# A change to a kernel

A Trainium2 kernel in Tile. Each change is traced through the code before it is run; then its result is given, and at the end why.

## The inputs

From the reference program:

~~~python
D_MODEL = 1024
BATCH = 1
SEQ = 1024
DEPTH = 1
CHUNK = 64
PLE_DIM = 256
N_MIXERS = 3
LN_EPS = 1e-5
DEEPNORM_ALPHA = (2 * DEPTH) ** 0.25
DEEPNORM_BETA = (8 * DEPTH) ** -0.25
A_HEADS = 4
A_DK = D_MODEL // 8
A_DV = D_MODEL // 4
A_CONV = 4
B_HEADS = 4
B_DK = D_MODEL // 8
B_DV = D_MODEL // 4
B_RANK = 16
B_TAU = 16.0
C_EXPAND = 128
C_HEADS = D_MODEL // C_EXPAND
C_DV = D_MODEL // C_HEADS
N_EXPERTS = 16
N_GROUPS = 4
EXPERTS_PER_GROUP = N_EXPERTS // N_GROUPS
TOP_K = 2
D_EXPERT = D_MODEL // 2
N_A = (DEPTH + N_MIXERS - 1) // N_MIXERS
N_B = (DEPTH + N_MIXERS - 2) // N_MIXERS
N_C = DEPTH // N_MIXERS
A_PROJ = 2 * A_HEADS * A_DK + 2 * A_HEADS * A_DV + 2 * A_HEADS
B_PROJ = 2 * B_HEADS * B_DK + 2 * B_HEADS * B_DV + B_RANK
C_PROJ = 2 * C_HEADS * C_EXPAND + 2 * C_HEADS * C_DV
kernel_name = 'hybrid_mlstm_gla_hgrn2_moe_trunk'
~~~

The reference program's inputs, by name, type and shape:

~~~text
x: float32 [1, 1024, 1024]
p: float32 [1, 1, 1024, 256]
ln1_g: float32 [1, 1024]
ln1_b: float32 [1, 1024]
ln2_g: float32 [1, 1024]
ln2_b: float32 [1, 1024]
mlstm_w_in: float32 [1, 1024, 3080]
mlstm_conv: float32 [1, 4, 1024]
mlstm_gate_b: float32 [1, 8]
mlstm_norm_g: float32 [1, 1024]
mlstm_w_out: float32 [1, 1024, 1024]
gla_w_in: float32 [0, 1024, 3088]
gla_w_a2: float32 [0, 16, 512]
gla_b_a: float32 [0, 512]
gla_norm_g: float32 [0, 1024]
gla_w_out: float32 [0, 1024, 1024]
hgrn_w_in: float32 [0, 1024, 4096]
hgrn_lb: float32 [1, 1024]
hgrn_norm_g: float32 [0, 1024]
hgrn_w_out: float32 [0, 1024, 1024]
router_w: float32 [1024, 16]
router_b: float32 [16]
exp_w_gate: float32 [1, 16, 1024, 512]
exp_w_up: float32 [1, 16, 1024, 512]
exp_w_down: float32 [1, 16, 512, 1024]
ple_w_proj: float32 [1, 256, 1024]
ple_w_gate: float32 [1, 1024, 1024]
~~~

## The kernel

This version passes the check below. Parts that the changes do not touch are left out, as marked.

~~~python
import math
from contextlib import ExitStack
import numpy as np
import concourse.bacc as bacc
import concourse.bass as bass
import concourse.tile as tile
from concourse import mybir
from concourse.bass_utils import run_bass_kernel_spmd
F32 = mybir.dt.float32
F32R = mybir.dt.float32r
BF = mybir.dt.bfloat16
I32 = mybir.dt.int32
AF = mybir.ActivationFunctionType
ALU = mybir.AluOpType
AX = mybir.AxisListType
PSUM = bass.MemoryType.PSUM
DRAM = bass.MemoryType.DRAM
T = 1024
D = 1024
NT = T // 128
ND = D // 128
H = 4
DK = 128
DV = 256
NE = 16
# ... lines 26 to 31 left out
BIG = 1.0e38
NMINI = 9
OVER = 128 * NE + 64 * NMINI
NOVER = 16
ORDER = [r for p in zip(range(NMINI), range(NMINI, NE)) for r in p] + list(range(NE - NMINI, NMINI))
POOL_SHARE = 4
def trunk(ctx, tc, io, out):
    nc = tc.nc
    V, S, G, PE, SP = nc.vector, nc.scalar, nc.gpsimd, nc.tensor, nc.sync
    def pool(name, bufs=1, **kw):
# ... lines 42 to 44 left out
    def split(hi, lo, src, eng=None):
        S.activation(hi, src, AF.Copy)
        (eng or V).tensor_tensor(lo, src, f32(hi), op=ALU.subtract)
    def product(ps, terms, start=True, stop=True):
        n = len(terms)
        for i, (a, b) in enumerate(terms):
            PE.matmul(ps, a, b, start=start and i == 0, stop=stop and i == n - 1)
    const = ctx.enter_context(pool("const"))
    dram = ctx.enter_context(tc.tile_pool(name="dram", bufs=1, space=DRAM))
    num_d = dram.tile([NT, 128, H, DV], F32, name="num_d")
    sig_d = dram.tile([NT, 128, H, DV], F32, name="sig_d")
    row_d = dram.tile([2, H, T], F32, name="row_d")
    x1_d = dram.tile([T, D], F32, name="x1_d")
    y_d = dram.tile([OVER + 128 * NOVER, D], F32, name="y_d")
    cm = const.tile([128, 3, 128], F32, name="cm")
    ident, tri, mpos = cm[:, 0], cm[:, 1], cm[:, 2]
    identr = const.tile([128, 128], F32R, name="identr")
    onec = const.tile([128, 4], F32, name="onec")
    epsc = const.tile([128, 1], F32, name="epsc")
    SPC = const.tile([128, H, NT, 4], F32, name="spc")
    den, ssq, hs, flo = (SPC[:, :, :, i] for i in range(4))
    rt = const
    slot = rt.tile([128, 2, NT], I32, name="slot")
    wtk = rt.tile([128, 2, NT], F32, name="wtk")
    val = rt.tile([128, NE, NT], F32, name="val")
    slf = rt.tile([128, 2, NT], F32, name="slf")
    rid = rt.tile([128, NE], I32, name="rid")
    trips = rt.tile([128, 1], I32, name="trips")
    obase = rt.tile([128, NE], F32, name="obase")
    oend = rt.tile([128, NE], F32, name="oend")
    c16 = rt.tile([128, 2, NE], F32, name="c16")
    io16, io16r = c16[:, 0], c16[:, 1]
    slots1 = rt.tile([128, 192], BF, name="slots1")
    tokid = rt.tile([128, NT, 2], BF, name="tokid")
    pcol = rt.tile([128, 1], F32, name="pcol")
    trb = rt.tile([128, 2, 128], BF, name="trb")
# ... lines 81 to 88 stand in the diff
        S.dma_start(c16, io["c16"].to_broadcast([128, 2, NE]))
        S.dma_start(pcol, io["pcol"])
        S.dma_start(s192, io["s192"].to_broadcast([128, 192]))
        S.dma_start(tk0, io["tokid"])
        S.dma_start(rb, io["rb"].to_broadcast([128, NE]))
# ... lines 94 to 100 stand in the diff
        wpool = pa.enter_context(pool("wA"))
        pmm = pa.enter_context(pool("pmm", bufs=3, space=PSUM))
        pr = ExitStack()
        rp = pr.enter_context(pool("rec", bufs=2, side="right"))
# ... lines 105 to 111 stand in the diff
        XL = [xpool.tile([128, ND, 512], F32R, name=f"xl{i}") for i in range(2)]
        def load_x(half, k2):
            raw = rp.tile([128, T], F32, name="xr", tag="qk", bufs=4)
            SP.dma_start(raw, io["xt"][half, k2])
            for k in (2 * k2, 2 * k2 + 1):
                split(XH[half][:, k], XL[half][:, k], raw[:, 512 * (k % 2):512 * (k % 2) + 512])
        def load_w(src, n):
            raw = wpool.tile([128, 1056], F32, name="wr", tag="wr", bufs=3)[:, :n]
            SP.dma_start(raw, src)
            hi = wpool.tile([128, 1056], F32R, name="wh", tag="wh", bufs=4)[:, :n]
            lo = wpool.tile([128, 1056], F32R, name="wl", tag="wl", bufs=4)[:, :n]
            split(hi, lo, raw)
            return hi, lo
        QK = {}
        def qk_units(*us, first=False):
            w, z = {}, {}
            for u in us:
                w[u] = [p.rearrange("p (k c) -> p k c", k=ND) for p in load_w(io["wqk"][u], ND * 128)]
                z[u] = rp.tile([128, T + 3], F32, name="z")
                G.memset(z[u][:, 0:3], 0.0)
            for half in range(2):
                ps = {u: pmm.tile([128, 512], F32, name="mm") for u in us}
                for k in range(ND):
                    if first and k % 2 == 0:
                        load_x(half, k // 2)
                    for u in us:
                        wh, wl = w[u]
                        product(ps[u], [(wh[:, k], XH[half][:, k]), (wh[:, k], XL[half][:, k]),
                                        (wl[:, k], XH[half][:, k])], k == 0, k == ND - 1)
                for u in us:
                    S.activation(z[u][:, 3 + 512 * half:515 + 512 * half], ps[u], AF.Copy)
            for u in us:
                a = rp.tile([128, T], F32, name="qk", tag="qk", bufs=4)
# ... lines 145 to 153 left out
        def vo_product(ps, w, t):
            half, o = divmod(t, 4)
            for k in range(ND):
                wh, wl = w[k // 4]
                xh = XH[half][:, k, 128 * o:128 * o + 128]
                xl = XL[half][:, k, 128 * o:128 * o + 128]
# ... lines 160 to 162 left out
        zg = rp.tile([128, NT, 2 * H], F32, name="zg", bufs=1)
        def v_unit(h):
            n = 264 if h == 0 else 256
            w = vo_weights(io["wv0"] if h == 0 else io["wv"][h - 1], n)
            for t in range(NT):
                ps = pmm.tile([128, 512], F32, name="mm")
                vo_product(ps[:, :n], w, t)
                vh = rp.tile([128, 258], F32R, name="vh", bufs=9)
                vl = rp.tile([128, 258], F32R, name="vl", bufs=9)
                split(vh[:, :256], vl[:, :256], ps[:, :256])
                G.tensor_copy(vh[:, 256:258], onec[:, 0:2])
                G.tensor_copy(vl[:, 256:258], onec[:, 1:3])
# ... lines 175 to 186 left out
        g4 = lambda name: rp.tile([128, NT, H], F32, name=name, bufs=1)
        li, lf, nlf, acol, bcol, wks = (g4(n) for n in ("li", "lf", "nlf", "acol", "bcol", "wks"))
        bc = rp.tile([128, H, 3, NT], F32, name="bc", bufs=1)
        decay = rp.tile([128, H, NT], F32, name="decay", bufs=1)
        def gates():
            V.tensor_tensor(zg, zg, gbias[:, None, :].to_broadcast([128, NT, 2 * H]), op=ALU.add)
# ... lines 193 to 196 left out
            S.activation(ex, ex, AF.Exp)
            S.activation(ex, ex, AF.Ln, bias=1.0)
            V.tensor_scalar(lf, fg, 0.0, None, op0=ALU.min)
            V.tensor_tensor(lf, lf, ex, op=ALU.subtract)
            V.tensor_scalar(nlf, lf, -1.0, None, op0=ALU.mult)
            M = rp.tile([128, NT, 128], F32, name="M", tag="wt", bufs=2)[:H]
            mm = rp.tile([H, 3, NT], F32, name="mrow", bufs=1)
            mx = rp.tile([H, NT + 1], F32, name="mst", bufs=1)
            V.memset(mx[:, 0:1], 0.0)
            pt = psm.tile([128, 128], F32, name="sm")
            for c in range(NT):
                PE.matmul(pt[:H, c:c + 1], lf[:, c], onec[:, 0:1], start=True, stop=True)
            V.tensor_copy(mm[:, 1], pt[:H, :NT])
            br = [pmm.tile([128, 512], F32, name="mm") for _ in range(2)]
            for c in range(NT):
                o = br[c // 4][:H, 128 * (c % 4):128 * (c % 4) + 128]
                PE.matmul(o, li[:, c], ident, start=True, stop=False)
                PE.matmul(o, nlf[:, c], tri, start=False, stop=True)
            for c in range(NT):
                brow = rp.tile([H, 128], F32, name="brow")
                V.tensor_copy(brow, br[c // 4][:H, 128 * (c % 4):128 * (c % 4) + 128])
                V.tensor_tensor_scan(M[:, c], brow, brow, mx[:, c:c + 1], op0=ALU.max, op1=ALU.max)
                V.tensor_tensor(mx[:, c + 1:c + 2], M[:, c, 127:128], mm[:, 1, c:c + 1], op=ALU.add)
            V.tensor_copy(mm[:, 0], mx[:, :NT])
            V.tensor_copy(mm[:, 2], M[:, :, 127])
            SP.dma_start(row_d[0], M.rearrange("h c j -> h (c j)"))
            wi = rp.tile([128, NT, 128], F32, name="wi", tag="wt", bufs=2)[:H]
            V.tensor_tensor(wi, mm[:, 0, :, None].to_broadcast([H, NT, 128]), M, op=ALU.subtract)
            S.activation(wi, wi, AF.Exp)
            SP.dma_start(row_d[1], wi.rearrange("h c j -> h (c j)"))
            pb = psm.tile([128, 128], F32, name="sm")
            for h in range(H):
                PE.matmul(pb[:, 24 * h:24 * h + 24], sel[:, h], mm.rearrange("h a c -> h (a c)"),
                          start=True, stop=True)
            V.tensor_copy(bc.rearrange("p h a c -> p (h a c)"), pb[:, :24 * H])
            pa_ = psm.tile([128, 128], F32, name="sm")
            PE.matmul(pa_[:, :NT * H], tri, lf.rearrange("p c h -> p (c h)"), start=True, stop=True)
            V.tensor_copy(acol.rearrange("p c h -> p (c h)"), pa_[:, :NT * H])
            V.tensor_tensor(bcol, li, acol, op=ALU.subtract)
            pm = psm.tile([128, 128], F32, name="sm")
            for c in range(NT):
                PE.transpose(pm[:, H * c:H * c + H], M[:, c], ident[:H, :H])
            V.tensor_tensor(flo.rearrange("p h c -> p c h"), acol,
                            pm[:, :NT * H].rearrange("p (c h) -> p c h", c=NT), op=ALU.add)
            S.activation(flo, flo, AF.Exp, scale=-1.0)
            V.tensor_tensor(wks, bcol, bc[:, :, 2].rearrange("p h c -> p c h"), op=ALU.subtract)
            S.activation(wks, wks, AF.Exp)
            V.tensor_scalar(wks, wks, KSCALE, None, op0=ALU.mult)
            V.tensor_tensor(decay, bc[:, :, 0], bc[:, :, 2], op=ALU.subtract)
            S.activation(decay, decay, AF.Exp)
# ... lines 247 to 253 stand in the diff
                V.scalar_tensor_tensor(wt[:, c], mb[:, c], bcol[:, c, h:h + 1], mpos,
                                       op0=ALU.subtract, op1=ALU.max)
            S.activation(wt, wt, AF.Exp, scale=-1.0)
            q, kk = QK[2 * h], QK[2 * h + 1]
            C = CH = CL = None
            small = lambda name: rp.tile([128, 128], F32R, name=name)
            for c in range(NT):
                cs = slice(128 * c, 128 * c + 128)
                qh, ql, kh, kl = small("qh"), small("ql"), small("kh"), small("kl")
                split(qh, ql, q[:, cs])
                split(kh, kl, kk[:, cs], G)
                st = psm.tile([128, 128], F32, name="sm")
                product(st, [(kh, qh), (kh, ql), (kl, qh)])
                P = rp.tile([128, 128], F32, name="P")
                V.scalar_tensor_tensor(P, st, KSCALE, wt[:, c], op0=ALU.mult, op1=ALU.mult)
                ph, pl = small("ph"), small("pl")
                split(ph, pl, P)
                vh, vl = VH[h, c], VL[h, c]
                nu = pnu.tile([128, 258], F32, name="nu")
                if c:
                    qs = rp.tile([128, 128], F32, name="qs")
                    G.tensor_tensor(qs, q[:, cs], wb[:, c], op=ALU.mult)
                    sh, sl = small("sh"), small("sl")
                    split(sh, sl, qs, G)
                    product(nu, [(sh, CH), (sh, CL), (sl, CH)], True, False)
                product(nu, [(ph, vh), (ph, vl), (pl, vh)], c == 0, True)
                nb = rp.tile([128, 256], F32, name="nb", bufs=3)
                S.activation(nb, nu[:, :256], AF.Copy)
                SP.dma_start(num_d[c, :, h], nb)
                sq = rp.tile([128, 256], F32, name="sq", bufs=1)
# ... lines 284 to 287 left out
                kn = psm.tile([128, 128], F32, name="sm")
                PE.transpose(kn, kk[:, cs], ident)
                uh, ul = small("uh"), small("ul")
                sc = wks[:, c, h:h + 1]
                S.activation(uh, kn, AF.Copy, scale=sc)
                V.scalar_tensor_tensor(ul, kn, sc, f32(uh), op0=ALU.mult, op1=ALU.subtract)
                U = puu.tile([128, 258], F32, name="U")
                product(U, [(uh, vh), (uh, vl), (ul, vh)])
                Cn = rp.tile([128, 258], F32, name="C")
# ... lines 297 to 301 left out
                CH = rp.tile([128, 258], F32R, name="CH")
                CL = rp.tile([128, 258], F32R, name="CL")
# ... lines 304 to 306 left out
        S.dma_start(gbias, io["gbias"].to_broadcast([128, 2 * H]))
        S.dma_start(sel, io["sel"])
# ... lines 309 to 317 left out
        for h in range(H):
            rec(h)
            if h == 1:
                zt = rp.tile([128, T], F32, name="zt", tag="mb", bufs=1)
                G.memset(zt, 0.0)
# ... lines 323 to 343 left out
        V.tensor_tensor(rd, rd, flo, op=ALU.max)
        V.reciprocal(rd, rd)
        V.tensor_tensor(tmp, rd, rd, op=ALU.mult)
        V.tensor_tensor(tmp, tmp, ssq, op=ALU.mult)
        S.activation(tmp, tmp, AF.Sqrt, bias=epsc, scale=1.0 / DV)
        V.reciprocal(tmp, tmp)
        V.tensor_tensor(hs, rd, tmp, op=ALU.mult)
        WH, WL = [], []
        def load_wout(k):
            raw = wpool.tile([128, 1056], F32, name="wr", tag="wr", bufs=3)[:, :D]
            SP.dma_start(raw, io["wout"][:, k])
            wh = wo.tile([128, D], F32R, name=f"woh{k}")
            wl = wo.tile([128, D], F32R, name=f"wol{k}")
            S.activation(wh, raw, AF.Copy, scale=ng[:, k:k + 1])
            V.scalar_tensor_tensor(wl, raw, ng[:, k:k + 1], f32(wh), op0=ALU.mult, op1=ALU.subtract)
            WH.append(wh)
            WL.append(wl)
# ... lines 361 to 365 left out
        def transposed(p, hi, lo, tagbase):
            res = []
            for i, src in enumerate((hi, lo)):
                dst = p.tile([128, ND, 128], F32R, name=f"{tagbase}{i}")
                for half in range(2):
                    pt = ptr.tile([128, 4, 128], F32R, name="tr")
                    for k in range(4):
                        kk = 4 * half + k
                        PE.transpose(pt[:, k], src[:, 128 * kk:128 * kk + 128], identr)
                    if i == 0:
                        S.activation(dst[:, 4 * half:4 * half + 4], f32(pt), AF.Copy)
                    else:
                        V.tensor_copy(dst[:, 4 * half:4 * half + 4], f32(pt))
                res.append(dst)
            return res
        def mixed(t):
# ... lines 382 to 390 left out
            split(yh, yl, nm.rearrange("p h e -> p (h e)"), G)
# ... lines 392 to 394 left out
    with ExitStack() as pb_:
# ... lines 396 to 403 left out
        S.dma_start(g1, io["ln1_g"].to_broadcast([128, D]))
        S.dma_start(b1, io["ln1_b"].to_broadcast([128, D]))
# ... lines 406 to 416 left out
        def norm1(t, z):
            xr = op.tile([128, D], F32, name="xres")
            SP.dma_start(xr, io["x"][128 * t:128 * t + 128])
            bs = op.tile([128, 2, 6], F32, name="bs")
            for n in range(2):
                ns = slice(512 * n, 512 * n + 512)
                V.scalar_tensor_tensor(z[:, ns], xr[:, ns], ALPHA, PSZ[t, n], op0=ALU.mult, op1=ALU.add)
                V.bn_stats(bs[:, n], z[:, ns])
            mv = op.tile([128, 4], F32, name="mv")
            V.bn_aggr(mv[:, 0:2], bs)
            S.activation(mv[:, 2:3], mv[:, 1:2], AF.Sqrt, bias=epsc)
            V.reciprocal(mv[:, 2:3], mv[:, 2:3])
            V.scalar_tensor_tensor(mv[:, 3:4], mv[:, 0:1], -1.0, mv[:, 2:3], op0=ALU.mult, op1=ALU.mult)
            S.activation(z, z, AF.Identity, bias=mv[:, 3:4], scale=mv[:, 2:3])
            V.tensor_tensor(z, z, g1, op=ALU.mult)
            V.tensor_tensor(z, z, b1, op=ALU.add)
            SP.dma_start(x1_d[128 * t:128 * t + 128], z)
            xh = op.tile([128, D], F32R, name="xh2")
            xl = op.tile([128, D], F32R, name="xl2")
            split(xh, xl, z, G)
            return xh, xl
        def logits(t, x):
            xth, xtl = transposed(op, *x, "xt")
            pl = prt.tile([128, 512], F32, name="pl")
            for k in range(ND):
                product(pl[:32, :128], [(RW[:, k].rearrange("p a e -> p (a e)"), xth[:, k]),
                                        (RZ[:, k].rearrange("p a e -> p (a e)"), xtl[:, k])],
                        k == 0, k == ND - 1)
            lt = op.tile([32, 128], F32, name="lt")
# ... lines 446 to 451 stand in the diff
            for n in range(2):
                ps = pmm.tile([128, 512], F32, name="mm")
                PSZ[t, n] = ps
                project(t, yt, ps, n)
                if n == 0 and t + 1 < NT:
                    ytn = mixed(t + 1)
            yt = ytn
            z = op.tile([128, D], F32, name="zres")
# ... lines 460 to 467 stand in the diff
        pm_ = ExitStack()
        mp = pm_.enter_context(pool("moe", bufs=2, side="right", reuse_waits="tile"))
        pmm = pe_.enter_context(pool("pmm3", bufs=4, space=PSUM, reuse_waits="tile"))
        ptr = pe_.enter_context(pool("ptr3", bufs=3, space=PSUM, reuse_waits="tile"))
        pix = pe_.enter_context(pool("pix3", bufs=1, space=PSUM, reuse_waits="tile"))
        pieces = [0]
        def new_piece():
            return (wp.tile([128, 2048], F32R, name="whi"), wp.tile([128, 2048], F32R, name="wlo"))
        def split_piece(raw, shape, into=None, eng=None):
            hi, lo = into or new_piece()
            pieces[0] += 1
            split(hi, lo, raw, eng or (G if pieces[0] % POOL_SHARE == 0 else V))
            a, b = shape
            return (hi.rearrange("p (a b) -> p a b", a=a), lo.rearrange("p (a b) -> p a b", a=a))
        def load_part(fetch, m, into=(None, None), eng=None):
            res = []
# ... lines 484 to 490 stand in the diff
            for c in range(NT):
                PE.matmul(pi[:width, :2], e[:, c], tokid[:, c], start=c == 0, stop=c == NT - 1)
            idx = mp.tile([128, 1], I32, name="idx", bufs=4)
            idf = mp.tile([128, 2], F32, name="idf", bufs=4)
            V.tensor_copy(idf[:width], pi[:width, :2])
            V.tensor_tensor(idx[:width], idf[:width, 0:1], idf[:width, 1:2], op=ALU.add)
            return idx
        def gather_x(idx, n):
            xg = mp.tile([128, D], F32, name="xg", tag="xg")
            G.indirect_dma_start(out=xg[:n], out_offset=None, in_=x1_d,
                                 in_offset=bass.IndirectOffsetOnAxis(ap=idx[:n, :1], axis=0))
            xh = mp.tile([128, D], F32R, name="xh", bufs=1)
            xl = mp.tile([128, D], F32R, name="xl", bufs=1)
            split(xh[:n], xl[:n], xg[:n])
            return xh, xl
        def tr_full(hi, lo, nk, name):
            res = []
            for i, src in enumerate((hi, lo)):
                dst = mp.tile([128, nk, 128], F32R, name=f"{name}{i}")
                for q in range(nk // 4):
                    pt = ptr.tile([128, 4, 128], F32R, name="tr")
                    for k in range(4):
                        kk = 4 * q + k
                        PE.transpose(pt[:, k], src[:, 128 * kk:128 * kk + 128], identr)
                    if i == 0:
                        S.activation(dst[:, 4 * q:4 * q + 4], f32(pt), AF.Copy)
                    else:
                        V.tensor_copy(dst[:, 4 * q:4 * q + 4], f32(pt))
                res.append(dst)
            return res
        def tr_mini(hi, lo, nk, name):
            dst = mp.tile([128, nk, 128], F32R, name=name, bufs=1)
            for q in range(nk // 4):
                pt = ptr.tile([128, 4, 128], F32R, name="tr")
                for k in range(4):
                    kk = 4 * q + k
                    for i, src in enumerate((hi, lo)):
                        PE.transpose(pt[:, k, 64 * i:64 * i + 64], src[:64, 128 * kk:128 * kk + 128],
# ... lines 529 to 532 left out
        def first_full(x, w):
            ps = pmm.tile([128, 512], F32, name="mm")
            xh, xl = x
            for k in range(ND):
                wh, wl = w[k // 4]
                product(ps, [(xh[:, k], wh[:, k % 4]), (xh[:, k], wl[:, k % 4]),
                             (xl[:, k], wh[:, k % 4])], k == 0, k == ND - 1)
            return ps
# ... lines 541 to 546 left out
        def fold(ps, dst):
            t = mp.tile([64, 512], F32, name="fold", bufs=1)
            S.activation(t, ps[64:], AF.Copy)
            V.tensor_tensor(dst, ps[:64], t, op=ALU.add)
        def hidden(g, u, n):
            sg = mp.tile([128, DE], F32, name="sg", bufs=1)
            S.activation(sg[:n], g[:n], AF.Silu)
            V.tensor_tensor(sg[:n], sg[:n], u[:n], op=ALU.mult)
            hh = mp.tile([128, DE], F32R, name="hh", bufs=1)
            hl = mp.tile([128, DE], F32R, name="hl", bufs=1)
            split(hh[:n], hl[:n], sg[:n])
            return hh, hl
        def full_out(h, w, dst):
            hh, hl = h
            yo = mp.tile([128, D], F32, name="yo")
# ... lines 562 to 570 left out
        def mini_out(h, w, dst):
            yo = mp.tile([128, D], F32, name="yo")
            for n in range(2):
                ps = pmm.tile([128, 512], F32, name="mm")
                ns = slice(512 * n, 512 * n + 512)
                for k in range(NF):
                    wh, wl = w[k // 2]
                    product(ps, [(h[:, k], wh[:, k % 2, ns]), (h[:, k], wl[:, k % 2, ns])],
                            k == 0, k == NF - 1)
                fold(ps, yo[:64, ns])
            dst(yo)
        W3 = (io["eg"], io["eu"], io["ed"])
        FETCH, IDX, X, XM, WG, WU, WD, EM = ({} for _ in range(8))
        mini = lambda i: ORDER[i] < NMINI
        def fetcher(r):
            ev = SP.value_load(rid[0:1, ORDER[r]:ORDER[r] + 1], min_val=0, max_val=NE - 1)
            def fetch(raw, m, half):
                SP.dma_start(raw, W3[m][bass.ds(ev, 1), half].rearrange("o p f -> (o p) f"))
            FETCH[r] = fetch
        def mark(r):
            width = 192 if mini(r) else 128
            e = mp.tile([128, NT, 192], BF, name="e")
            for c in range(NT):
                V.tensor_scalar(e[:, c, :width], slots1[:, :width], val[:, ORDER[r], c:c + 1], None, op0=ALU.is_equal)
            EM[r] = e
        def locate(r):
            e = EM[r]
            i0 = find_tokens(e[:, :, :128], 128)
            X[r] = gather_x(i0, 128)
            if mini(r):
# ... lines 601 to 606 stand in the diff
            if mini(r):
                XM[r] = tr_mini(*XM[r], ND, "xm")
        def ffirst(r, m, w):
            return first_full(X[r], w)
        def mfirst(r, m, w, name):
            if not mini(r):
                return None
            s_ = mp.tile([64, DE], F32, name=name, bufs=1)
            fold(first_mini(XM[r], w), s_)
            return s_
        def extra_piece(src, shape):
            raw = wp.tile([128, 2048], F32, name="wraw", bufs=4)
            SP.dma_start(raw, src)
            return split_piece(raw, shape)
        def embed_part(i):
            return [extra_piece(io["pgw"][2 * i + j], (2, D)) for j in range(2)]
        last = NE - 1
        first_slot = lambda i: 128 * ORDER[i] + 64 * min(ORDER[i], NMINI)
        space = [mp.tile([128, D], F32, name="yo") for _ in range(2)]
        used = [0, 0]
        def carve(*shape):
            n = math.prod(shape)
            j = 0 if used[0] + n <= D else 1
# ... lines 630 to 774 stand in the diff
            V.tensor_tensor(ohb[:, 0], ohb[:, 0], io16, op=ALU.mult)
            ef = mp.tile([128, 4], F32, name="ef", bufs=1)
            V.tensor_reduce(ef[:, 0:1], ohb[:, 0], axis=AX.X, op=ALU.add)
            wi = mp.tile([128, 4], I32, name="wi", bufs=1)
            for j in range(2):
# ... lines 780 to 786 stand in the diff
            V.tensor_copy(svb, sv)
            e2 = mp.tile([128, 2, NT, 128], BF, name="e2", tag="xg")
            for k in range(2):
                V.tensor_tensor(e2[:, k], slots1[:, None, :128].to_broadcast([128, NT, 128]),
                                svb[:, k, :, None].to_broadcast([128, NT, 128]), op=ALU.is_equal)
            V.tensor_tensor(e2[:, 0], e2[:, 0], e2[:, 1], op=ALU.add)
            idx = find_tokens(e2[:, 0], 128)
            x = tr_full(*gather_x(idx, 128), ND, "xt")
            def fetch(raw, m, half):
                src = W3[m].rearrange("e i p f -> (e i p) f")
                G.indirect_dma_start(out=raw, out_offset=None, in_=src,
                                     in_offset=bass.IndirectOffsetOnAxis(ap=wi[:, half:half + 1], axis=0))
            own = [new_piece() for _ in range(2)]
            g = first_full(x, load_part(fetch, 0, own))
            u = first_full(x, load_part(fetch, 1, own))
            h = tr_full(*hidden(g, u, 128), NF, "ht")
            full_out(h, load_part(fetch, 2, own), lambda yo: G.indirect_dma_start(
                out=y_d, out_offset=bass.IndirectOffsetOnAxis(ap=wi[:, 2:3], axis=0),
# ... lines 805 to 817 stand in the diff
            if r < last:
                WG[r + 1] = load_part(FETCH[r + 1], 0)
            else:
                pwt = extra_piece(io["ppw"], (2, D))
                pxt = extra_piece(io["pt"], (2, D))
            WD[r] = load_part(FETCH[r], 2)
            WU[r + 1] = load_part(FETCH[r + 1], 1) if r < last else embed_part(0)
            if r + 2 < NE:
                mark(r + 2)
            if r < last:
                g = first_full(X[r + 1], WG[r + 1])
            hf = tr_full(*hf, NF, "ht")
            if mini(r):
                hm = tr_mini(*hidden(gm, um, 64), NF, "hm")
            if r < last:
                turn_mini(r + 1)
            if r + 2 < NE:
                locate(r + 2)
            b0 = first_slot(r)
            full_out(hf, WD[r], lambda yo: SP.dma_start(y_d[b0:b0 + 128], yo))
            if r < last:
                gm = mfirst(r + 1, 0, WG[r + 1], "gs")
            if mini(r):
                mini_out(hm, WD[r], lambda yo: SP.dma_start(y_d[b0 + 128:b0 + 192], yo[:64]))
        pm_.close()
        op = pe_.enter_context(pool("fin", bufs=2, side="right", reuse_waits="tile"))
        WE = WU[NE] + embed_part(1)
        PP = []
        for t in range(NT):
            if t % 2 == 0:
                pbuf = wp.tile([128, 2, D], F32, name="pbuf", tag="wraw", bufs=4)
            PP.append(pbuf[:, t % 2])
# ... lines 850 to 859 left out
        S.dma_start(g2, io["ln2_g"].to_broadcast([128, D]))
        S.dma_start(b2, io["ln2_b"].to_broadcast([128, D]))
        def norm2(t):
            ts = slice(128 * t, 128 * t + 128)
            y = [op.tile([128, D], F32, name=f"y{k}") for k in range(2)]
            for k in range(2):
                G.indirect_dma_start(out=y[k], out_offset=None, in_=y_d,
                                     in_offset=bass.IndirectOffsetOnAxis(ap=slot[:, k, t:t + 1], axis=0))
# ... lines 868 to 870 left out
            for k in range(2):
                V.scalar_tensor_tensor(z, y[k], wtk[:, k, t:t + 1], z, op0=ALU.mult, op1=ALU.add)
# ... lines 873 to 878 left out
            V.reciprocal(mv[:, 2:3], mv[:, 2:3])
# ... lines 880 to 883 left out
            xh = op.tile([128, D], F32R, name="xh", bufs=1)
            xl = op.tile([128, D], F32R, name="xl", bufs=1)
            split(xh, xl, z, G)
            return z, xh, xl
        def turn2(xh, xl):
            res = []
            for i, src in enumerate((xh, xl)):
                dst = op.tile([128, ND, 128], F32R, name=f"x2t{i}")
                for q in range(2):
                    pt = ptr.tile([128, 4, 128], F32R, name="tr")
                    for k in range(4):
                        kk = 4 * q + k
                        PE.transpose(pt[:, k], src[:, 128 * kk:128 * kk + 128], identr)
# ... lines 897 to 900 left out
                res.append(dst)
            return res
# ... lines 903 to 923 left out
def _layout(x, p, ln1_g, ln1_b, ln2_g, ln2_b, mlstm_w_in, mlstm_conv, mlstm_gate_b, mlstm_norm_g,
# ... lines 925 to 929 left out
    kp = lambda a: a.reshape(ND, 128, a.shape[1]).transpose(1, 0, 2)
# ... lines 931 to 939 left out
    d["wv0"] = kp(np.concatenate([w[:, v0:v0 + DV], w[:, g0:]], axis=1))
# ... lines 941 to 951 left out
    d["cm"] = np.stack([np.eye(128), low, np.where(low, 0.0, 1.0e5)], axis=1)
    d["sel"] = np.eye(H)[:, :, None] * np.ones(128)
# ... lines 954 to 957 left out
    d["tokid"] = np.stack([np.ones((128, 1)) * 128 * np.arange(NT), i[:, None] * np.ones(NT)], axis=2)
    d["rb"] = c(router_b)[None]
# ... lines 960 to 972 left out
def kernel(**inputs):
    arrays = _layout(**inputs)
    nc = bacc.Bacc("TRN2", target_bir_lowering=False, num_devices=1)
    _build(nc, {n: a.shape for n, a in arrays.items()})
    r = run_bass_kernel_spmd(nc, [arrays], core_ids=[0])
    return r.results[0]["out"].reshape(1, T, D)
~~~

## The check

Each version is built for the chip and then run in the instruction-level simulator with its race detector on. The run must end, and the outputs must be finite and agree with the reference within bounds. A version can fail by a data race, a semaphore race, a deadlock, NaN or inf, wrong values, a read of memory that it has not written, or a refusal by the build. The simulator fills memory that was never written with NaN and refuses most reads of bytes that still belong to an earlier tile. Tile gives a tile its slot at its first write; tiles of one tag take their slots in the order in which the code first writes them, while other ready work may be reordered; a deadlock over slots is found when the kernel is built.

## Change 1, to the kernel above

~~~diff
--- before.py
+++ after.py
@@ -81,8 +81,11 @@
     rb = rt.tile([128, NE], F32, name="rb")
     LG = rt.tile([128, NT, NE], F32, name="LG")
     cur = rt.tile([128, 2], F32, name="cur")
-    AB = rt.tile([128, NT, NE], BF, name="AB")
-    ACC = rt.tile([128, NT + 1, NE], BF, name="ACC")
+    SC = rt.tile([128, NT, NE], F32, name="SC")
+    OH = rt.tile([128, 2, NT, NE], F32, name="OH")
+    AB = rt.tile([128, NE, NT], BF, name="AB")
+    AI = rt.tile([128, NE, NT], BF, name="AI")
+    RS = rt.tile([128, NE, NT], BF, name="RS")
     def routing_constants(p):
         s192 = p.tile([128, 1056], F32, name="s192", tag="wr", bufs=3)[:, :192]
         tk0 = p.tile([128, 1056], F32, name="tk0", tag="wr", bufs=3)[:, :2 * NT].rearrange("p (c i) -> p c i", c=NT)
@@ -94,7 +97,10 @@
         V.tensor_copy(slots1, s192)
         V.tensor_copy(tokid, tk0)
         V.tensor_tensor(trb[:, 0], tri, ident, op=ALU.subtract)
+        V.tensor_scalar(trb[:, 0], trb[:, 0], 1.0, None, op0=ALU.subtract)
         V.memset(trb[:, 1], 1.0)
+        V.memset(RS, 1.0)
+        V.memset(RS[:, :, 0:1], 0.0)
     pw = ExitStack()
     with ExitStack() as pa:
         xpool = pa.enter_context(pool("xT"))
@@ -105,7 +111,7 @@
         psm = pr.enter_context(pool("psm", bufs=2, space=PSUM, side="right"))
         pnu = pr.enter_context(pool("pnu", bufs=2, space=PSUM, side="right"))
         puu = pr.enter_context(pool("puu", bufs=1, space=PSUM, side="right"))
-        sel = rp.tile([H, H, 128], F32, name="sel", bufs=1)
+        sel = rp.tile([128, NT, 128], F32, name="sel", tag="wb", bufs=2)[:H, :H]
         taps = rp.tile([128, 2 * H, 4], F32, name="taps", bufs=1)
         gbias = rp.tile([128, 2 * H], F32, name="gbias", bufs=1)
         XH = [xpool.tile([128, ND, 512], F32R, name=f"xh{i}") for i in range(2)]
@@ -247,7 +253,7 @@
         def rec(h):
             mb = rp.tile([128, NT, 128], F32, name="mb", bufs=1)
             SP.dma_start(mb.rearrange("p c j -> p (c j)"), row_d[0, h][None, :].to_broadcast([128, T]))
-            wb = rp.tile([128, NT, 128], F32, name="wb", bufs=2)
+            wb = rp.tile([128, NT, 128], F32, name="wb", tag="wb", bufs=2)
             SP.dma_start(wb.rearrange("p c j -> p (c j)"), row_d[1, h][None, :].to_broadcast([128, T]))
             wt = rp.tile([128, NT, 128], F32, name="wt", tag="wt", bufs=2)
             for c in range(NT):
@@ -446,6 +452,49 @@
             V.tensor_copy(lt, pl[:32, :128])
             PE.matmul(pl[:, 256:256 + NE], lt, st2, start=True, stop=True)
             V.tensor_copy(LG[:, t], pl[:, 256:256 + NE])
+        def select(c0, c1):
+            n = c1 - c0
+            tt = V.tensor_tensor
+            tmp_ = lambda *sh: op.tile([128, *sh], F32, name=f"sel{len(tmps)}_{n}", bufs=1)
+            tmps = []
+            def new(*sh):
+                t = tmp_(*sh)
+                tmps.append(t)
+                return t
+            over = lambda a, k: a[:, :, None].to_broadcast([128, n, k])
+            flat = lambda a: a.rearrange("p c g -> p (c g)")
+            lg, sc = LG[:, c0:c1], SC[:, c0:c1]
+            bm, sm, sl = new(n), new(n), new(n, NE)
+            V.tensor_reduce(bm, lg, axis=AX.X, op=ALU.max)
+            tt(sc, lg, over(bm, NE), op=ALU.subtract)
+            S.activation(sc, sc, AF.Exp)
+            V.tensor_reduce(sm, sc, axis=AX.X, op=ALU.add)
+            V.reciprocal(sm, sm)
+            tt(sc, sc, over(sm, NE), op=ALU.mult)
+            tt(sl, sc, rb[:, None, :].to_broadcast([128, n, NE]), op=ALU.add)
+            s4 = sl.rearrange("p c (g i) -> p (c g) i", i=4)
+            gmx, gmn = new(n * 4, 2), new(n * 4, 2)
+            tt(gmx, s4[:, :, 0:4:2], s4[:, :, 1:4:2], op=ALU.max)
+            tt(gmn, s4[:, :, 0:4:2], s4[:, :, 1:4:2], op=ALU.min)
+            t1, t2, t3 = new(n, 4), new(n, 4), new(n, 4)
+            tt(flat(t1), gmx[:, :, 0], gmx[:, :, 1], op=ALU.min)
+            tt(flat(t2), gmn[:, :, 0], gmn[:, :, 1], op=ALU.max)
+            tt(flat(t3), gmx[:, :, 0], gmx[:, :, 1], op=ALU.max)
+            tt(t1, t1, t2, op=ALU.max)
+            tt(t1, t3, t1, op=ALU.add)
+            def first_max(o, a, k):
+                V.tensor_reduce(bm, a, axis=AX.X, op=ALU.max)
+                tt(o, a, over(bm, k), op=ALU.is_equal)
+                tt(o, o, io16r[:, None, :k].to_broadcast([128, n, k]), op=ALU.mult)
+                V.tensor_reduce(bm, o, axis=AX.X, op=ALU.max)
+                tt(o, o, over(bm, k), op=ALU.is_equal)
+            first_max(t2, t1, 4)
+            V.tensor_scalar(t2, t2, 1.0, BIG, op0=ALU.subtract, op1=ALU.mult)
+            tt(s4, s4, flat(t2)[:, :, None].to_broadcast([128, n * 4, 4]), op=ALU.add)
+            first_max(OH[:, 0, c0:c1], sl, NE)
+            V.scalar_tensor_tensor(sl, OH[:, 0, c0:c1], -3.0 * BIG, sl, op0=ALU.mult, op1=ALU.add)
+            first_max(OH[:, 1, c0:c1], sl, NE)
+            tt(AB[:, :, c0:c1].rearrange("p e c -> p c e"), OH[:, 0, c0:c1], OH[:, 1, c0:c1], op=ALU.add)
         PSZ = {}
         x1s = None
         for t in range(NT):
@@ -460,8 +509,11 @@
             x1n = norm1(t, z)
             if x1s is not None:
                 logits(t - 1, x1s)
+            if t == NT - 1:
+                select(0, NT - 2)
             x1s = x1n
         logits(NT - 1, x1s)
+        select(NT - 2, NT)
     pw.close()
     with ExitStack() as pe_:
         wp = pe_.enter_context(pool("moew", bufs=6, reuse_waits="tile"))
@@ -484,7 +536,7 @@
             for half in range(2):
                 raw = wp.tile([128, 2048], F32, name="wraw", bufs=4)
                 fetch(raw, m, half)
-                res.append(split_piece(raw, (4, 512) if m < 2 else (2, D), into[half], eng))
+                res.append(split_piece(raw, (4, 512) if m < 2 else (2, D), into[half], eng and eng[half]))
             return res
         def find_tokens(e, width):
             pi = pix.tile([128, 512], F32, name="pi")
@@ -601,6 +653,7 @@
                 IDX[r] = find_tokens(e[:, :, 128:192], 64)
         def turn(r):
             X[r] = tr_full(*X[r], ND, "xt")
+        def gather_mini(r):
             if mini(r):
                 XM[r] = gather_x(IDX[r], 64)
         def turn_mini(r):
@@ -630,145 +683,98 @@
             v = space[j][:, used[j]:used[j] + n]
             used[j] += n
             assert used[j] <= D
-            if len(shape) == 2:
-                v = v.rearrange("p (a b) -> p a b", a=shape[0])
+            if len(shape) > 1:
+                names = "abc"[:len(shape)]
+                v = v.rearrange(f"p ({' '.join(names)}) -> p {' '.join(names)}", **dict(zip(names, shape)))
             return v
-        r3 = lambda: carve(NT, NE)
-        r2 = lambda w=NT: carve(w)
-        def over(a, k=NE):
-            return a[:, :, None].to_broadcast([128, NT, k])
-        def per_e(a):
-            return a[:, None, :].to_broadcast([128, NT, NE])
+        r1 = lambda: carve(NE)
         tt = V.tensor_tensor
-        mx, sm = r2(), r2()
-        sc, sel_ = r3(), r3()
-        V.tensor_reduce(mx, LG, axis=AX.X, op=ALU.max)
-        tt(sc, LG, over(mx), op=ALU.subtract)
-        S.activation(sc, sc, AF.Exp)
-        V.tensor_reduce(sm, sc, axis=AX.X, op=ALU.add)
-        V.reciprocal(sm, sm)
-        tt(sc, sc, over(sm), op=ALU.mult)
-        tt(sel_, sc, per_e(rb), op=ALU.add)
-        s4 = sel_.rearrange("p c (g i) -> p (c g) i", i=4)
-        gmx, gmn = carve(NT * 4, 2), carve(NT * 4, 2)
-        tt(gmx, s4[:, :, 0:4:2], s4[:, :, 1:4:2], op=ALU.max)
-        tt(gmn, s4[:, :, 0:4:2], s4[:, :, 1:4:2], op=ALU.min)
-        t1, t2 = carve(NT, 4), carve(NT, 4)
-        flat = lambda a: a.rearrange("p c g -> p (c g)")
-        tt(flat(t1), gmx[:, :, 0], gmx[:, :, 1], op=ALU.min)
-        tt(flat(t2), gmn[:, :, 0], gmn[:, :, 1], op=ALU.max)
-        tt(t1, t1, t2, op=ALU.max)
-        tt(flat(t2), gmx[:, :, 0], gmx[:, :, 1], op=ALU.max)
-        tt(t1, t2, t1, op=ALU.add)
-        bm = r2()
-        def first_max(a, k):
-            o = carve(NT, k)
-            V.tensor_reduce(bm, a, axis=AX.X, op=ALU.max)
-            tt(o, a, over(bm, k), op=ALU.is_equal)
-            tt(o, o, io16r[:, None, :k].to_broadcast([128, NT, k]), op=ALU.mult)
-            V.tensor_reduce(bm, o, axis=AX.X, op=ALU.max)
-            tt(o, o, over(bm, k), op=ALU.is_equal)
-            return o
-        og = first_max(t1, 4)
-        og16 = og[:, :, :, None].to_broadcast([128, NT, 4, 4])
-        four = lambda a: a.rearrange("p c (g i) -> p c g i", i=4)
-        msk = r3()
-        V.tensor_copy(four(msk), og16)
-        tt(sel_, sel_, msk, op=ALU.mult)
-        V.tensor_scalar(msk, msk, 1.0, BIG, op0=ALU.subtract, op1=ALU.mult)
-        tt(sel_, sel_, msk, op=ALU.add)
-        oh1 = first_max(sel_, NE)
-        V.scalar_tensor_tensor(flat(sel_), flat(oh1), -3.0 * BIG, flat(sel_), op0=ALU.mult, op1=ALU.add)
-        oh2 = first_max(sel_, NE)
-        ab = AB
-        tt(ab, oh1, oh2, op=ALU.add)
-        pref = pix.tile([128, 512], F32, name="pi")[:, :NT * NE].rearrange("p (c e) -> p c e", c=NT)
+        flat = lambda a: a.rearrange("p a b -> p (a b)")
+        over_e = lambda a: a[:, None, :].to_broadcast([128, NT, NE])
+        rows = lambda a: a[:, :, None].to_broadcast([128, NE, NE])
+        cols = lambda a: a[:, None, :].to_broadcast([128, NE, NE])
+        incl = AI
+        V.tensor_tensor_scan(flat(incl), flat(RS), flat(AB), 0.0, op0=ALU.mult, op1=ALU.add)
         cntp = pmm.tile([128, 512], F32, name="mm")[:, :NE]
-        acc = ACC
-        V.memset(acc[:, 0], 0.0)
-        for c in range(NT):
-            tt(acc[:, c + 1], acc[:, c], ab[:, c], op=ALU.add)
-        PE.matmul(flat(pref), trb[:, 0], flat(ab), start=True, stop=False)
-        PE.matmul(flat(pref), trb[:, 1], flat(acc[:, :NT]), start=False, stop=True)
-        PE.matmul(cntp, trb[:, 1], acc[:, NT], start=True, stop=True)
-        scr = r3()
-        for k, oh in enumerate((oh1, oh2)):
-            tt(scr, sc, oh, op=ALU.mult)
-            V.tensor_reduce(wtk[:, k], scr, axis=AX.X, op=ALU.add)
-        den_ = r2()
-        tt(den_, wtk[:, 0], wtk[:, 1], op=ALU.add)
-        V.reciprocal(den_, den_)
-        tt(wtk, wtk, den_[:, None, :].to_broadcast([128, 2, NT]), op=ALU.mult)
-        cnt, key, rank, cap, base, ob = (r2(NE) for _ in range(6))
+        prefp = pix.tile([128, 512], F32, name="pi")[:, :NT * NE]
+        PE.matmul(cntp, trb[:, 1], incl[:, :, NT - 1], start=True, stop=True)
+        PE.matmul(prefp, trb[:, 0], flat(AB), start=True, stop=False)
+        PE.matmul(prefp, trb[:, 1], flat(incl), start=False, stop=True)
+        pref = prefp.rearrange("p (e c) -> p c e", c=NT)
+        cnt, key, rank, cap, base, ob, idr, exc, osl, dlt, zero16 = (r1() for _ in range(11))
+        big = carve(NE, NE)
+        big2 = carve(NE, NE)
         V.tensor_copy(cnt, cntp)
         V.scalar_tensor_tensor(key, cnt, 16.0, io16r, op0=ALU.mult, op1=ALU.add)
-        big = carve(NE, NE)
-        rows = lambda a: a[:, :, None].to_broadcast([128, NE, NE])
-        cols = lambda a: a[:, None, :].to_broadcast([128, NE, NE])
         tt(big, cols(key), rows(key), op=ALU.is_gt)
         V.tensor_reduce(rank, big, axis=AX.X, op=ALU.add)
-        tt(big, cols(rank), rows(io16), op=ALU.is_equal)
-        tt(big, big, cols(io16), op=ALU.mult)
-        idr = r2(NE)
-        V.tensor_reduce(idr, big, axis=AX.X, op=ALU.add)
+        V.tensor_scalar(cap, rank, float(NMINI), 64.0, op0=ALU.is_lt, op1=ALU.mult)
+        tt(big2, cols(rank), rows(io16), op=ALU.is_equal)
+        V.tensor_scalar(cap, cap, 128.0, None, op0=ALU.add)
+        tt(big2, big2, cols(io16), op=ALU.mult)
+        fit, v1 = carve(NT, NE), carve(NT, NE)
+        tt(fit, pref, over_e(cap), op=ALU.is_lt)
+        V.tensor_reduce(idr, big2, axis=AX.X, op=ALU.add)
+        V.scalar_tensor_tensor(v1, pref, 1.0, fit, op0=ALU.add, op1=ALU.mult)
         V.tensor_copy(rid, idr)
+        pk, qk = carve(2, NT, NE), carve(2, NT, NE)
+        va, rk = carve(2, NT), carve(2, NT)
+        both = lambda a: a[:, None].to_broadcast([128, 2, NT, NE])
+        for k in range(2):
+            tt(qk[:, k], OH[:, k], over_e(rank), op=ALU.mult)
+            tt(pk[:, k], OH[:, k], v1, op=ALU.mult)
+        V.tensor_reduce(rk, qk, axis=AX.X, op=ALU.add)
+        V.tensor_reduce(va, pk, axis=AX.X, op=ALU.add)
+        vk = pk.rearrange("p k c e -> p k (c e)").rearrange("p k (e c) -> p k e c", c=NT)
+        for k in range(2):
+            tt(vk[:, k], rk[:, k, None, :].to_broadcast([128, NE, NT]),
+               io16[:, :, None].to_broadcast([128, NE, NT]), op=ALU.is_equal)
+        for k in range(2):
+            tt(vk[:, k], vk[:, k], va[:, k, None, :].to_broadcast([128, NE, NT]), op=ALU.mult)
+        tt(val, vk[:, 0], vk[:, 1], op=ALU.add)
         fetcher(0)
-        WG[0] = load_part(FETCH[0], 0, eng=G)
-        V.tensor_scalar(cap, rank, float(NMINI), 64.0, op0=ALU.is_lt, op1=ALU.mult)
-        V.tensor_scalar(cap, cap, 128.0, None, op0=ALU.add)
+        mark(0)
+        locate(0)
+        WG[0] = load_part(FETCH[0], 0, eng=(G, V))
         V.tensor_scalar(base, rank, float(NMINI), 64.0, op0=ALU.min, op1=ALU.mult)
         V.scalar_tensor_tensor(base, rank, 128.0, base, op0=ALU.mult, op1=ALU.add)
-        exc = r2(NE)
         tt(exc, cnt, cap, op=ALU.subtract)
-        ob8 = carve(NE, 8)
+        ob8 = big[:, :, :8]
         thr = carve(8)
         V.tensor_scalar(thr, io16[:, :8], 128.0, None, op0=ALU.mult)
         tt(ob8, exc[:, :, None].to_broadcast([128, NE, 8]), thr[:, None, :].to_broadcast([128, NE, 8]),
            op=ALU.is_gt)
         V.tensor_reduce(ob, ob8, axis=AX.X, op=ALU.add)
-        zero16 = r2(NE)
         V.memset(zero16, 0.0)
         V.tensor_tensor_scan(oend, ob, zero16, 0.0, op0=ALU.add, op1=ALU.add)
         tt(obase, oend, ob, op=ALU.subtract)
         V.tensor_copy(trips, oend[:, NE - 1:NE])
-        osl, dlt = r2(NE), r2(NE)
         V.scalar_tensor_tensor(osl, obase, 128.0, cap, op0=ALU.mult, op1=ALU.subtract)
         V.tensor_scalar(osl, osl, float(OVER), None, op0=ALU.add)
         tt(dlt, base, osl, op=ALU.subtract)
-        fit, smat = r3(), sel_
-        tt(fit, pref, per_e(cap), op=ALU.is_lt)
-        tt(smat, pref, per_e(osl), op=ALU.add)
-        tt(scr, fit, per_e(dlt), op=ALU.mult)
-        tt(smat, smat, scr, op=ALU.add)
-        v1 = msk
-        V.scalar_tensor_tensor(flat(v1), flat(pref), 1.0, flat(fit), op0=ALU.add, op1=ALU.mult)
-        vk = carve(NE, NT)
-        va = carve(2, NT)
-        rk = r2()
-        for k, oh in enumerate((oh1, oh2)):
-            tt(scr, smat, oh, op=ALU.mult)
-            V.tensor_reduce(slf[:, k], scr, axis=AX.X, op=ALU.add)
-            tt(scr, v1, oh, op=ALU.mult)
-            V.tensor_reduce(va[:, k], scr, axis=AX.X, op=ALU.add)
-            tt(scr, oh, per_e(rank), op=ALU.mult)
-            V.tensor_reduce(rk, scr, axis=AX.X, op=ALU.add)
-            o = vk if k == 0 else big[:, :, :NT]
-            tt(o, rk[:, None, :].to_broadcast([128, NE, NT]), io16[:, :, None].to_broadcast([128, NE, NT]),
-               op=ALU.is_equal)
-            tt(o, o, va[:, k, None, :].to_broadcast([128, NE, NT]), op=ALU.mult)
-        tt(val, vk, big[:, :, :NT], op=ALU.add)
+        smat = v1
+        tt(smat, pref, over_e(osl), op=ALU.add)
+        tt(fit, fit, over_e(dlt), op=ALU.mult)
+        tt(smat, smat, fit, op=ALU.add)
+        for k in range(2):
+            tt(qk[:, k], OH[:, k], smat, op=ALU.mult)
+        V.tensor_reduce(slf, qk, axis=AX.X, op=ALU.add)
         V.tensor_copy(slot, slf)
+        for k in range(2):
+            tt(qk[:, k], OH[:, k], SC, op=ALU.mult)
+        V.tensor_reduce(wtk, qk, axis=AX.X, op=ALU.add)
+        wsum = carve(NT)
+        tt(wsum, wtk[:, 0], wtk[:, 1], op=ALU.add)
+        V.reciprocal(wsum, wsum)
+        tt(wtk, wtk, wsum[:, None, :].to_broadcast([128, 2, NT]), op=ALU.mult)
         V.memset(cur, 0.0)
         V.memset(cur[:, 0:1], float(OVER - 1))
-        mark(0)
-        locate(0)
         turn(0)
-        WU[0] = load_part(FETCH[0], 1, eng=G)
+        WU[0] = load_part(FETCH[0], 1, eng=(V, G))
         mark(1)
-        turn_mini(0)
         n_over = nc.values_load(trips[0:1, 0:1], min_val=0, max_val=NOVER)
         with tc.If(n_over > 0), tc.For_i(0, n_over):
-            ohb = mp.tile([128, 2, NE], F32, name="ohb", bufs=1)
+            ohb = mp.tile([128, 2, NE], F32, name="ohb", tag="ohb", bufs=1)
             V.tensor_scalar(ohb[:, 0], obase, cur[:, 1:2], None, op0=ALU.is_le)
             V.tensor_scalar(ohb[:, 1], oend, cur[:, 1:2], None, op0=ALU.is_gt)
             V.tensor_tensor(ohb[:, 0], ohb[:, 0], ohb[:, 1], op=ALU.mult)
@@ -780,7 +786,7 @@
                 V.tensor_scalar(ef[:, 1:2], ef[:, 0:1], 2.0, float(j), op0=ALU.mult, op1=ALU.add)
                 V.scalar_tensor_tensor(wi[:, j:j + 1], ef[:, 1:2], 128.0, pcol, op0=ALU.mult, op1=ALU.add)
             V.scalar_tensor_tensor(wi[:, 2:3], cur[:, 0:1], 1.0, pcol, op0=ALU.add, op1=ALU.add)
-            sv = mp.tile([128, 2, NT], F32, name="sv", bufs=1)
+            sv = mp.tile([128, 2, NE], F32, name="sv", tag="ohb", bufs=1)[:, :, :NT]
             V.tensor_scalar(sv, slf, cur[:, 0:1], None, op0=ALU.subtract)
             V.tensor_scalar(sv, sv, 0.0, 129.0, op0=ALU.max, op1=ALU.min)
             svb = mp.tile([128, 2, NT], BF, name="svb", bufs=1)
@@ -805,13 +811,16 @@
                 in_=yo, in_offset=None))
             V.tensor_scalar(cur[:, 0:1], cur[:, 0:1], 128.0, None, op0=ALU.add)
             V.tensor_scalar(cur[:, 1:2], cur[:, 1:2], 1.0, None, op0=ALU.add)
+        g = first_full(X[0], WG[0])
+        gather_mini(0)
+        turn_mini(0)
         locate(1)
-        g = first_full(X[0], WG[0])
         gm = mfirst(0, 0, WG[0], "gs")
         for r in range(NE):
             if r < last:
                 fetcher(r + 1)
                 turn(r + 1)
+                gather_mini(r + 1)
             u = first_full(X[r], WU[r])
             hf = hidden(g, u, 128)
             um = mfirst(r, 1, WU[r], "us")
~~~

### Trace

1. Hunks in order.
 - Constants: `SC`, `OH`, `AB` (now [128,NE,NT]), `AI`, `RS` enter `const`; `ACC` goes.
 - `routing_constants`: `trb[:, 0]` loses 1; `RS` is filled with 1 and with 0 at c=0.
 - `sel` moves to tag `wb` (bufs 2), shared with `wb` in `rec`.
 - New `select(c0, c1)` with scratch in `op`, called for 0..6 and 6..8.
 - `load_part` takes an engine pair.
 - `turn` is split into `turn` and `gather_mini`.
 - Routing block: scan, three matmuls, `carve` up to 3-D, `mark(0)`/`locate(0)` moved ahead of the `smat` read of `pref`.
 - Overflow loop: `sv` shares tag `ohb`. After it: `g`, `gather_mini(0)`, `turn_mini(0)`, `locate(1)`.

2. Prefix arithmetic. The old value was strict·AB[c] plus ones·(sum of chunks before c). The scan gives `incl[e,c]` as the sum over chunks up to and including c, per partition. Ones·incl[c] holds chunk c once too often, and (strict − 1)·AB[c] takes it out. At c=0: strict·AB − ones·AB + ones·AB = strict·AB. At c=7 the remainder is chunks 0..6. `cntp` takes `incl[:, :, 7]`, all eight chunks. Entries of `trb[:, 0]` are −1 or 0 and `incl` is at most 8, all exact in bf16.

3. Scan reset. The flat order is e outer, c inner, and `RS[:, :, 0:1]` is 0, so with op0 mult and op1 add the state at (e,0) becomes AB[e,0]. `RS` is written by two V memsets under the name read later. The output is bf16 while the state sequence is small integers. Would the build object to a bf16 scan output as low-precision accumulation? The Trainium skill does not say, and the printed lines contain no such refusal; this remains a residual risk.

4. `sel` in tag `wb`. The tile is [128,8,128] cut to [4,4,128], matching `io["sel"]`. First writes: `sel`, wb(0), wb(1). wb(1) needs the slot of `sel`, whose last readers are the four `pb` matmuls in `gates`. They feed `bc` and depend on no `wb`. wb(2) takes wb(0)'s slot after rec(0). No cycle.

5. `select` coverage. At t=7, `logits(6, x1s)` has run, so `LG[:, 0:6]` is written; the second call follows `logits(7)`. Together they fill c=0..7 of `SC`, `OH` and `AB`. `rb`, `io16r` and `LG` are const tiles filled earlier. Names `sel{i}_{n}` differ between n=6 and n=2, so no scratch tile collides.

6. Selection values. Group score: max of `gmx` plus the larger of min(`gmx`) and max(`gmn`), the top two of four. `first_max(t2, t1, 4)` writes `t2` after its old value was consumed into `t1`. Then `t2` is 0 or −1e38. Adding it leaves the chosen group untouched and gives others about −1e38. The first pick gets −3e38, inside fp32, so no inf; the second pick comes from the same group, whose other members are small numbers. This equals the old mask. The write `AB[:, :, c0:c1].rearrange("p e c -> p c e")` has shape [128,n,16] like its inputs.

7. `carve` totals. Space 0: 11·16=176, `big` 432, `big2` 688, `fit` 816, `v1` 944. `pk` would reach 1200, so it goes to space 1: 256, then `qk` 512. `va` 960, `rk` 976, `thr` 984, `wsum` 992, all at most 1024. `ob8` reuses `big` after `rank` was reduced from it. The 3-D rearrange receives a, b and c.

8. `vk` over `pk`. `va` reduces `pk` before `vk` is written, on the same engine and inside one tile, so Tile tracks the overlap. The view is [128,2,16,8]; `rk[:, k, None, :]` broadcasts to [128,16,8]. `val` gets v1 in the row whose number equals the expert's rank, as before. All reads of `v1` precede `smat = v1`.

9. PSUM operands: `cnt`, `fit`, `v1` and `smat` each have one PSUM input, and the Trainium skill's PSUM page allows VectorE one. `pref` as [c step 1, e step 8] is a read of whole fp32 words. Both prefix matmuls form one group in their bank; `cntp` sits in a different bank.

10. The suspicion with weight: `prefp` takes the single `pi` slot of `pix`, and `locate(0)` calls `find_tokens`, whose matmul first-writes another `pi`. Yet `tt(smat, pref, over_e(osl))` reads `pref` later in the code. Does this lock? Tags must be one: pmm3 4 + ptr3 3 + pix 1 is already 8 banks. The matmul into the new `pi` needs the release of `prefp`, hence the `smat` read. That read needs `osl` (from `obase`, `cap`), `pref`, and the free `v1`. `obase` comes from `oend`, `ob`, `exc`, `cnt`: all V work without an index, gather or `pi`. Nothing in the chain needs `find_tokens`. The slot rule orders only first writes of the tag, and ready V work may go ahead of blocked work, so the `smat` read is issued first. The V copies `idf`/`idx` wait for PE, but need not be queued before it. No necessary cycle.

11. Weights around it: `WG[0]` takes two `whi`/`wlo` pairs, `WU[0]` two, `own` two, total 6. The splits read SBUF only, so G is legal. `eng and eng[half]` yields None for other callers.

12. Mini gather after the loop. `IDX[0]` is the second `idx` tile, the loop's is the third; `locate(1)` makes the fourth, so `IDX[0]` is intact. `xh`/`xl` (bufs 1): `turn(0)` reads the first pair before the loop, the loop uses its own, then `gather_mini(0)`, `turn_mini(0)`, `locate(1)` follow in that order. `X[0]` holds one `xt` slot and the loop's `x` the other. `mark(1)` fills the second `e`. ORDER[1] is 9, not mini, so `locate(1)` calls `find_tokens` once.

13. `sv` in tag `ohb`: the last printed `ohb` read is the reduce into `ef[:, 0:1]`, and `sv`'s first write follows; 2·16·4 bytes each. It cannot cycle. In the main loop `gather_mini(r + 1)` follows `turn(r + 1)`, the old sequence.

14. Space: const grows by 512+1024+256+256+256−256−288 = 1760 bytes, while `sel` frees 2048 in `rec`. `op` gains about 1.6 KB; its total cannot be formed because pool lines are left out.

15. Weighing: the arithmetic agrees with the old block and no unwritten read or race was found. The riskiest access is the late `pref` read beside `find_tokens` in the one-slot pool, closed by `smat`'s inputs depending on V work alone. Residual risks are the bf16 scan output and unseen space totals. A pass is expected.

Verdict before the run: it passes the check (chance of passing: 77 in 100).

### Result

The version passed the check.

## Why change 1 passed

A near version deadlocked:

~~~text
DeadlockException: Deadlock detected!
Tile e_6842 (needed by I-6843, InstTensorScalarPtr from kernel.py::646) is waiting for a slot of tag 'e' (without tag= or offset=, a tile's tag is its name) of pool 'moe' (bufs=2); all of that tag's slots are held by e_6113, e_6575.
Tile xh_6188 (needed by I-6136, BassTileConditionalBlock from kernel.py::775) is waiting for a slot of tag 'xh' (without tag= or offset=, a tile's tag is its name) of pool 'moe' (bufs=1); all of that tag's slots are held by xh_6097.
If the tiles on a line above must be live at the same time, raise bufs= for their tag or give some of them another tag.
  line 982, in kernel: _build(nc, {n: a.shape for n, a in arrays.items()})
[cut]
~~~

From that version to this one:

~~~diff
--- before.py
+++ after.py
@@ -654,4 +654,5 @@
         def turn(r):
             X[r] = tr_full(*X[r], ND, "xt")
+        def gather_mini(r):
             if mini(r):
                 XM[r] = gather_x(IDX[r], 64)
@@ -812,4 +813,5 @@
             V.tensor_scalar(cur[:, 1:2], cur[:, 1:2], 1.0, None, op0=ALU.add)
         g = first_full(X[0], WG[0])
+        gather_mini(0)
         turn_mini(0)
         locate(1)
@@ -819,4 +821,5 @@
                 fetcher(r + 1)
                 turn(r + 1)
+                gather_mini(r + 1)
             u = first_full(X[r], WU[r])
             hf = hidden(g, u, 128)
~~~

Tag `xh` has `bufs=1`, and `gather_x` writes it for rank 0, for rank 0's mini part and inside the overflow block. `X[0]`'s pair is read by `turn(0)` before the block. The mini pair's reader is `turn_mini(0)`, which stands after it. Code and message together give the rule: Tile schedules the block as one unit, so a one-slot tile first written before the block and last read after it, by a reader that cannot run ahead of the block, starves a tile of that tag inside.

In the near version `turn(0)` itself ran `gather_x(IDX[0], 64)`. The message shows `xh_6188`, needed by the `BassTileConditionalBlock`, waiting while `xh_6097` holds the only slot; `xh_6097` is that mini gather's tile: the only lines that differ move this gather, and with it moved the build passes. Its reader `turn_mini(0)` would have to run ahead of the block, but `tr_mini` first-writes tiles of tag `tr`, and the block's own `tr` tiles come earlier in code order. The `e` line is likely a consequence: `mark` tiles whose readers follow the stuck block keep both slots.

Here `def gather_mini(r):` takes the gather out of `turn`, and `gather_mini(0)` stands after the block, directly before `turn_mini(0)`. When the block starts, `turn(0)` has read the only live pair, and the block's pair is consumed by its own `tr_full`. Tile found the near fault while building, so no program reached a chip.

The trace in hindsight. The forecast was right. Step 12 decided it: it puts `turn(0)` before the loop and `gather_mini(0)`, `turn_mini(0)` after it on the one-slot `xh`/`xl`, though it never says that the other order locks, and step 15 ranked the `pix` slot as riskiest. False: step 14, "`op` gains about 1.6 KB"; the tiles hold 276 floats for n=6 and 92 for n=2, 368·4 = 1472 bytes. The pass settles two open doubts for this build: the bf16 scan output (step 3) and the space total (step 14, which rested on left-out pool lines). It also shows that the late `pref` read of step 10 does not lock.

To carry over. When a gather into a `bufs=1` tag is moved around a Tile conditional block that writes the same tag, check that the last reader of every earlier tile of that tag stands before the block, and that a tile of that tag read after the block is also first written after it.
